# A change to a kernel

A Trainium2 kernel in raw Bass. Each change is traced through the code before it is run; then its result is given, and at the end why.

## The inputs

From the reference program:

~~~python
D_MODEL = 1024
BATCH = 1
SEQ = 512
DEPTH = 1
EPS = 1e-6
SGU_CHUNK = 128
SGU_GROUPS = 8
SGU_WIDTH = D_MODEL
SGU_GROUP_DIM = SGU_WIDTH // SGU_GROUPS
GLA_HEADS = 4
GLA_DK = D_MODEL // 2
GLA_DV = D_MODEL
GLA_HEAD_DK = GLA_DK // GLA_HEADS
GLA_HEAD_DV = GLA_DV // GLA_HEADS
GLA_LOWRANK = 16
GLA_GATE_NORMALIZER = 16.0
GLA_CHUNK = 64
D_FF = -(-(8 * D_MODEL) // (3 * 256)) * 256
IN_SIZES = (SGU_WIDTH, SGU_WIDTH, GLA_DK, GLA_DK, GLA_DV, GLA_DV, GLA_LOWRANK, D_MODEL, D_MODEL)
IN_COLS = 2 * SGU_WIDTH + 2 * GLA_DK + 2 * GLA_DV + GLA_LOWRANK + 2 * D_MODEL
kernel_name = "hybrid_gmlp_gla_gated_merge"
_drawn_inputs = setup_inputs
def setup_inputs(seed: int = 0) -> dict:
    key = jax.random.key(seed)
    ks = jax.random.split(key, 24)
    L = DEPTH
    nrm = jax.random.normal
    def dense(k, fan_in, fan_out):
        return nrm(k, (L, fan_in, fan_out), jnp.float32) * fan_in ** -0.5
    def gain(k, d):
        return 1.0 + 0.05 * nrm(k, (L, d), jnp.float32)
    return {
        "x": nrm(ks[0], (BATCH, SEQ, D_MODEL), jnp.float32),
        "norm1_w": gain(ks[1], D_MODEL),
        "w_in": dense(ks[2], D_MODEL, IN_COLS),
        "b_in": 0.02 * nrm(ks[3], (L, IN_COLS), jnp.float32),
        "sgu_ln_w": gain(ks[4], SGU_WIDTH),
        "sgu_ln_b": 0.02 * nrm(ks[5], (L, SGU_WIDTH), jnp.float32),
        "sgu_w": 0.5 * SGU_CHUNK ** -0.5 * nrm(ks[6], (L, SGU_GROUPS, SGU_CHUNK, SGU_CHUNK), jnp.float32),
        "sgu_b": 1.0 + 0.1 * nrm(ks[7], (L, SGU_GROUPS, SGU_CHUNK), jnp.float32),
        "w_gk2": dense(ks[8], GLA_LOWRANK, GLA_DK),
        "b_gk": 0.1 * nrm(ks[9], (L, GLA_DK), jnp.float32),
        "gla_norm_w": gain(ks[10], GLA_HEAD_DV),
        "w_branch_a": dense(ks[11], SGU_WIDTH, D_MODEL),
        "w_branch_b": dense(ks[12], GLA_DV, D_MODEL),
        "w_out": dense(ks[13], D_MODEL, D_MODEL),
        "norm2_w": gain(ks[14], D_MODEL),
        "w_ffn_gate": dense(ks[15], D_MODEL, D_FF),
        "w_ffn_up": dense(ks[16], D_MODEL, D_FF),
        "w_ffn_down": dense(ks[17], D_FF, D_MODEL),
        "final_norm_w": 1.0 + 0.05 * nrm(ks[18], (D_MODEL,), jnp.float32),
    }
def setup_inputs(seed=0):
    import zlib
    import numpy as np
    out = dict(_drawn_inputs(seed))
    spreads = {}
    factors = {'b_in': 3.514,
     'sgu_ln_w': 8.0,
     'sgu_ln_b': 38.011,
     'b_gk': 4.032,
     'gla_norm_w': 3.379,
     'sgu_b': 2.785,
     'norm2_w': 2.834}
    for name, (base, spread) in spreads.items():
        noise = np.random.default_rng([zlib.crc32(name.encode()), seed]).standard_normal(out[name].shape)
        drawn = base * np.exp(spread * noise) if base else spread * noise
        out[name] = __import__('jax').numpy.asarray(drawn.astype(out[name].dtype))
    for name, factor in factors.items():
        out[name] = (out[name] * factor).astype(out[name].dtype)
    return out
~~~

## The kernel

This version passes the check below. Parts that the changes do not touch are left out, as marked.

~~~python
from contextlib import ExitStack
import numpy as np
import concourse.bass as bass
from concourse import mybir
ALU = mybir.AluOpType
ACT = mybir.ActivationFunctionType
F32 = mybir.dt.float32
F32R = mybir.dt.float32r
BF16 = mybir.dt.bfloat16
U8 = mybir.dt.uint8
P = 128
SEQ = 512
D = 1024
TT = SEQ // P
KD = D // P
HEADS = 4
DK = 128
DV = 256
CHUNK = 64
NCH = SEQ // CHUNK
GROUPS = 8
LOWRANK = 16
DFF = 2816
KF = DFF // P
EPS = 1e-6
GATE_NORM = 16.0
KV_BANKS = (2, 3, 4, 5)
BLK = 2048
HALF = 512
C_U, C_V, C_Q, C_K, C_VG, C_R, C_LR, C_GA, C_GB = 0, 1024, 2048, 2560, 3072, 4096, 5120, 5136, 6160
B_VG = 0
B_QK = 8
B_RU = 12
B_MERGE = 20
B_OUT = 36
B_FFN = 40
FFN_IT = DFF // 256
B_DOWN = B_FFN + 2 * FFN_IT
DOWN_BLKS = KF // 2
N_BLKS = B_DOWN + DOWN_BLKS
K_QK, K_LR, K_R, K_U, K_GA, K_GB, K_BGK, K_GN, K_N1, K_N2, K_END = 0, 8, 9, 17, 25, 33, 41, 45, 47, 55, 63
WARM_UP = 17
KB = 1024
BASE = 16512
def build(nc, x, x_t, wstream, w_lr, cols, vbias, lnw, lnb, sgub, sgu_wt, w_gk2, ident_d, causal_d, finalw, out):
    with ExitStack() as ctx:
        def sb(name, kb, shape, dtype=F32):
            return nc.alloc_sbuf_tensor_at(name, shape, dtype, offset=BASE + int(kb * KB))
        def sem(name):
            return ctx.enter_context(nc.semaphore(name))
        raw = [sb(f"raw{s}", 8 * s, [P, BLK]) for s in range(2)]
        w_hi = [sb(f"w_hi{s}", 16 + 8 * s, [P, BLK], F32R) for s in range(2)]
        w_lo = [sb(f"w_lo{s}", 32 + 8 * s, [P, BLK], F32R) for s in range(2)]
        xt_hi = sb("xt_hi", 48, [P, KD, SEQ], F32R)
        xt_lo = sb("xt_lo", 64, [P, KD, SEQ], F32R)
# ... lines 56 to 62 left out
        ya_lo = sb("ya_lo", 96, [P, KD, SEQ], F32R)
        h = sb("h", 80, [P, TT, D])
        hn = sb("hn", 96, [P, 2, D])
        fw = sb("fw", 108, [P, D])
        xn_in = sb("xn_in", 112, [P, TT, D])
        vbias_bc = sb("vbias_bc", 128, [P, 2, D])
        lnw_bc = sb("lnw_bc", 136, [P, D])
        lnb_bc = sb("lnb_bc", 140, [P, D])
# ... lines 71 to 75 left out
        qk = sb("qk", 144, [P, 2 * HEADS, SEQ])
        yb_hi = sb("yb_hi", 144, [P, KD, SEQ], F32R)
        yb_lo = sb("yb_lo", 160, [P, KD, SEQ], F32R)
        htmp = [sb(f"htmp{s}", 144 + 4 * s, [P, 2, 4, P]) for s in range(2)]
        sq_junk0 = sb("sq_junk0", 190, [P, D])
        sq_junk = sb("sq_junk", 160, [P, D])
        sq_junk2 = sb("sq_junk2", 176, [P, D])
        g = sb("g", 160, [P, HEADS, SEQ])
        cum = sb("cum", 168, [P, NCH, CHUNK])
        rest = sb("rest", 170, [P, NCH, CHUNK])
        expb = sb("expb", 172, [P, NCH, CHUNK])
        ah = [sb(f"ah{s}", 160 + 4 * s, [P, 2, SEQ], F32R) for s in range(2)]
        al = [sb(f"al{s}", 168 + 4 * s, [P, 2, SEQ], F32R) for s in range(2)]
        ken = sb("ken", 176, [P, TT, P])
        osq = sb("osq", 176, [P, SEQ])
        sct = sb("sct", 178, [P, TT, P])
# ... lines 92 to 102 left out
        sg_b = sb("sg_b", 180, [P, 2, SEQ])
        prod_a = sb("prod_a", 184, [P, 2, SEQ])
        prod_b = sb("prod_b", 188, [P, 2, SEQ])
        sil = sb("sil", 176, [P, 2, SEQ])
        sgub_bc = sb("sgub_bc", 197, [P, GROUPS, P])
        swt = sb("swt", 201, [P, GROUPS, P])
        ident = sb("ident", 205, [P, P])
# ... lines 110 to 120 left out
        causal_f = sb("causal_f", 194.5, [P, P])
        bnst = sb("bnst", 194, [P, TT, 2, 6])
        bnag = sb("bnag", 194.25, [P, TT, 2])
        bank = [ctx.enter_context(nc.psum_tensor(f"bank{b}", [P, HALF], F32)) for b in range(8)]
        raw_landed = [sem(f"raw_landed{s}") for s in range(2)]
        first_half_low, second_half_low = sem("first_half_low"), sem("second_half_low")
        hi_ready, lo_ready, block_used = sem("hi_ready"), sem("lo_ready"), sem("block_used")
        x_landed = [sem(f"x_landed{t}") for t in range(TT)]
        xt_landed = [sem(f"xt_landed{q}") for q in range(4)]
# ... lines 130 to 132 left out
        h_landed, fw_landed, lr_landed = sem("h_landed"), sem("fw_landed"), sem("lr_landed")
# ... lines 134 to 140 left out
        turned, turned_w, xt_hi_ready, xt_ready = sem("turned"), sem("turned_w"), sem("xt_hi_ready"), sem("xt_ready")
# ... lines 142 to 160 left out
            sem("branch_done"), sem("branch_free"), sem("prod_ready"), sem("msum_ready"), sem("mg_hi_ready"))
        gate_done, up_done, sil_ready, act_ready = sem("gate_done"), sem("up_done"), sem("sil_ready"), sem("act_ready")
        ah_ready, al_ready = sem("ah_ready"), sem("al_ready")
        first_ms_ready = sem("first_ms_ready")
        h0_low = sem("h0_low")
        y_ready, y_stored = sem("y_ready"), sem("y_stored")
        block = ctx.enter_context(nc.Block())
        def wk(t, s):
            return t[s][:, :].rearrange("p (k n) -> p k n", k=KD)
# ... lines 170 to 172 left out
        def _(sp):
# ... lines 174 to 181 left out
            for t in range(2):
                sp.dma_start(xn_in[:, t, :], x[t * P:(t + 1) * P, :]).then_inc(x_landed[t], 16)
            sp.wait_ge(block0_low, 1)
            with sp.Fori(1, N_BLKS // 2) as i:
                for s in range(2):
                    sp.wait_ge(hi_ready, i * 2 + (s - 1))
                    sp.wait_ge(lo_ready, i * 2 + (s - 1))
                    sp.dma_start(raw[s][:, :], wstream[bass.ds(i * 2 + s, 1)].rearrange("a p n -> (a p) n")
                                 ).then_inc(raw_landed[s], 16)
            sp.wait_ge(hi_ready, N_BLKS - 2)
            sp.wait_ge(lo_ready, N_BLKS - 2)
            sp.dma_start(raw[0][:, :], wstream[N_BLKS - 1]).then_inc(raw_landed[0], 16)
            for t in range(TT - 1):
                sp.wait_ge(y_ready, 2 * t + 2)
                sp.dma_start(out[t * P:(t + 1) * P, :], h[:, t, :]).then_inc(y_stored, 16)
            for hf in range(2):
                sp.wait_ge(y_ready, 2 * TT - 1 + hf)
# ... lines 199 to 202 left out
        def _(pool):
            def low(b, s, landed):
                pool.wait_ge(raw_landed[s], landed)
                pool.wait_ge(hi_ready, b + 1)
                pool.tensor_tensor(w_lo[s][:, :], raw[s][:, :], w_hi[s][:, :], ALU.subtract).then_inc(lo_ready, 1)
            def low_shared(b, s, landed):
                pool.wait_ge(raw_landed[s], landed)
                pool.wait_ge(hi_ready, b + 1)
                pool.tensor_tensor(w_lo[s][:, 0:D], raw[s][:, 0:D], w_hi[s][:, 0:D], ALU.subtract
                                   ).then_inc(first_half_low, 1)
                pool.wait_ge(first_half_low, 1)
                pool.wait_ge(second_half_low, 1)
                pool.sem_inc(lo_ready, 1)
            pool.wait_ge(raw_landed[0], 16)
            pool.wait_ge(hi_ready, 1)
            pool.tensor_tensor(w_lo[0][:, D:BLK], raw[0][:, D:BLK], w_hi[0][:, D:BLK], ALU.subtract).then_inc(lo_ready, 1)
            low(1, 1, 16)
            pool.wait_ge(swt_landed, 16)
# ... lines 221 to 225 left out
            low(B_FFN, 0, 8 * B_FFN + 16)
            for hf in range(2):
                pool.wait_ge(xt_hi_ready, 4 + hf + 1)
                pool.tensor_tensor(xt_lo[:, 4 * hf:4 * hf + 4, 0:P], htmp[0][:, hf],
                                   xt_hi[:, 4 * hf:4 * hf + 4, 0:P], ALU.subtract).then_inc(h0_low, 1)
            low(B_FFN + 1, 1, 8 * B_FFN + 16)
            low_shared(B_FFN + 2, 0, 8 * (B_FFN + 4))
            low(B_FFN + 3, 1, 8 * (B_FFN + 4))
            with pool.Fori(B_FFN // 2 + 2, N_BLKS // 2) as i:
                for s in range(2):
                    low(i * 2 + s, s, i * 16 + 16)
            low(N_BLKS - 1, 0, 16 * (N_BLKS // 2 + 1))
        @block.scalar
        def _(a):
# ... lines 240 to 244 left out
            def high2(b, s, used, n):
                a.wait_ge(used, n)
                high(b, s, (b - s) * 8 + 16)
            def stats(src, t, junk, n0):
                a.activation(junk[:, :], src, ACT.Square, accum_out=ms[:, t:t + 1]).then_inc(sq_sum, 1)
                a.wait_ge(sq_sum, n0 + t + 1)
                a.activation(sd[:, t:t + 1], ms[:, t:t + 1], ACT.Sqrt, bias=eps, scale=1.0 / D).then_inc(sd_ready, 1)
            def split_turned(tmp, t):
                for hf in range(2):
                    a.wait_ge(turned_w, 2 * t + hf + 1)
                    a.activation(xt_hi[:, 4 * hf:4 * hf + 4, t * P:(t + 1) * P], tmp[:, hf], ACT.Copy
                                 ).then_inc(xt_hi_ready, 1)
            def x_high(q):
                a.wait_ge(weighed, 2 * q + 2)
                a.activation(xw_hi[:, 2 * q:2 * q + 2, :], xw[:, 2 * q:2 * q + 2, :], ACT.Copy).then_inc(xw_hi_ready, 1)
            x_high(0)
            a.wait_ge(first_half_landed, 16)
# ... lines 262 to 372 left out
                                 ).then_inc(mg_hi_ready, 1)
            a.wait_ge(branch_done, 2 * KD)
            a.dma_start(h[:, :, :], x.rearrange("(t p) n -> p t n", p=P)).then_inc(h_landed, 16)
            a.dma_start(fw[:, :], finalw.partition_broadcast(P)).then_inc(fw_landed, 16)
            for j in range(3):
                high2(B_OUT + 2 + j, j % 2, block_used, 6 + j + 1)
            a.activation(warm[0], eps, ACT.Sqrt)
            def stats_h(t):
                a.wait_ge(acc_free, 24 + 2 * t + 2)
                stats(h[:, t, :], t, sq_junk, TT)
            def normalise_h(t):
                a.wait_ge(rstd_ready, TT + t + 1)
                if t >= 2:
                    a.wait_ge(turned, 2 * (t - 1))
                a.activation(hn[:, t % 2, :], h[:, t, :], ACT.Identity, scale=rstd[:, t:t + 1]).then_inc(norm_ready, 1)
            stats_h(0)
            normalise_h(0)
            stats_h(1)
            normalise_h(1)
            split_turned(htmp[0], 0)
            split_turned(htmp[1], 1)
            high2(B_FFN + 1, 1, acc_done, 24)
            stats_h(2)
            normalise_h(2)
            stats_h(3)
            normalise_h(3)
            split_turned(htmp[0], 2)
            split_turned(htmp[1], 3)
            def gates(i, first=False):
                for t in range(2):
                    a.wait_ge(gate_done, i * 2 + (t + 1))
                    if not first:
                        a.wait_ge(act_ready, i * 2 + (t - 1))
                    a.activation(sil[:, t, :], bank[t][:, :], ACT.Silu).then_inc(sil_ready, 1)
                high2(i * 2 + (B_FFN + 2), 0, gate_done, i * 2 + 2)
                high2(i * 2 + (B_FFN + 3), 1, up_done, i * 2 + 2)
            def act_high(m, s):
                a.activation(ah[s][:, :, :], act[:, bass.ds(m * 2, 2), :], ACT.Copy).then_inc(ah_ready, 1)
            gates(0, True)
            a.wait_ge(act_ready, 2)
            act_high(0, 0)
            with a.Fori(1, FFN_IT) as i:
                gates(i)
            act_high(1, 1)
            high2(B_DOWN + 2, 0, block_used, 9 + 1)
            a.wait_ge(act_ready, KF)
            act_high(2, 0)
            with a.Fori(0, 4) as i:
                for s in range(2):
# ... lines 422 to 437 left out
        def _(v):
# ... lines 439 to 441 left out
            v.wait_ge(keep_set, 1)
            v.memset(keep[:, :].rearrange("p (c t) -> p c t", t=CHUNK)[:, :, 0:1], 0.0).then_inc(keep_set, 1)
            v.wait_ge(par_landed, 16)
            def weigh_turned(tmp, t):
                for hf in range(2):
                    n = 2 * t + hf
                    v.wait_ge(turned, n + 1)
                    if t == 2:
                        v.wait_ge(h0_low, hf + 1)
                    elif t == 3:
                        v.wait_ge(xt_ready, 4 + hf + 1)
                    w = par[:, K_N2 + 4 * hf:K_N2 + 4 * hf + 4].unsqueeze(2).broadcast_to([P, 4, P])
                    v.tensor_tensor(tmp[:, hf], bank[2 * t + hf][:, :].rearrange("p (k t) -> p k t", k=4), w, ALU.mult
                                    ).then_inc(turned_w, 1)
            def low_turned(tmp, t):
                for hf in range(2):
                    v.wait_ge(xt_hi_ready, 4 + 2 * t + hf + 1)
                    v.tensor_tensor(xt_lo[:, 4 * hf:4 * hf + 4, t * P:(t + 1) * P], tmp[:, hf],
                                    xt_hi[:, 4 * hf:4 * hf + 4, t * P:(t + 1) * P], ALU.subtract).then_inc(xt_ready, 1)
            def low_second_half(b, s, landed):
                v.wait_ge(raw_landed[s], landed)
                v.wait_ge(hi_ready, b + 1)
                v.tensor_tensor(w_lo[s][:, D:BLK], raw[s][:, D:BLK], w_hi[s][:, D:BLK], ALU.subtract
                                ).then_inc(second_half_low, 1)
            for q in range(4):
                v.wait_ge(xt_landed[q], 16)
                for k in (2 * q, 2 * q + 1):
# ... lines 469 to 625 left out
            def residual(t, n0):
                for hf in range(2):
                    v.wait_ge(acc_done, n0 + 2 * t + hf + 1)
                    hs = h[:, t, hf * HALF:(hf + 1) * HALF]
                    v.tensor_tensor(hs, bank[2 * t + hf][:, :], hs, ALU.add).then_inc(acc_free, 1)
            v.wait_ge(h_landed, 16)
            def rstd_h(t):
                v.wait_ge(sd_ready, TT + t + 1)
                v.reciprocal(rstd[:, t:t + 1], sd[:, t:t + 1]).then_inc(rstd_ready, 1)
            residual(0, 16)
            rstd_h(0)
            residual(1, 16)
            rstd_h(1)
            weigh_turned(htmp[0], 0)
            residual(2, 16)
            weigh_turned(htmp[1], 1)
            low_turned(htmp[1], 1)
            rstd_h(2)
            residual(3, 16)
            rstd_h(3)
            weigh_turned(htmp[0], 2)
            low_turned(htmp[0], 2)
            weigh_turned(htmp[1], 3)
            low_turned(htmp[1], 3)
            def gated(i):
                for t in range(2):
                    v.wait_ge(sil_ready, i * 2 + (t + 1))
                    v.wait_ge(up_done, i * 2 + (t + 1))
                    v.tensor_tensor(act[:, bass.ds(i * 2 + t, 1), :], bank[2 + t][:, :].unsqueeze(1),
                                    sil[:, t:t + 1, :], ALU.mult).then_inc(act_ready, 1)
            def act_low(m, s):
                v.wait_ge(ah_ready, m + 1)
                v.tensor_tensor(al[s][:, :, :], act[:, bass.ds(m * 2, 2), :], ah[s][:, :, :], ALU.subtract
                                ).then_inc(al_ready, 1)
            low_second_half(B_FFN + 2, 0, 8 * (B_FFN + 4))
            gated(0)
            act_low(0, 0)
            with v.Fori(1, FFN_IT) as i:
                gated(i)
            act_low(1, 1)
            act_low(2, 0)
            with v.Fori(0, 4) as i:
                for s in range(2):
                    act_low(i * 2 + (3 + s), 1 - s)
# ... lines 670 to 687 left out
        def _(pe):
# ... lines 689 to 695 left out
            def arrived(b):
                pe.wait_ge(hi_ready, b + 1)
                pe.wait_ge(lo_ready, b + 1)
            def tile_T(dst, wh, wl, t, rh, rl, ts=slice(0, SEQ)):
                cs = slice(t * P, (t + 1) * P)
                for k in range(KD):
                    pe.matmul(dst, wh[:, k, cs], rh[:, k, ts], start=(k == 0), stop=False)
                    pe.matmul(dst, wh[:, k, cs], rl[:, k, ts], start=False, stop=False)
                    last = pe.matmul(dst, wl[:, k, cs], rh[:, k, ts], start=False, stop=(k == KD - 1))
                return last
            def block_N(s, lh, ll, first, last, before=None, between=None, order=range(TT)):
                wh, wl = wn(w_hi, s), wn(w_lo, s)
                for t in order:
                    if before is not None:
                        before(t)
                    for hf in range(2):
                        cs = slice(hf * HALF, (hf + 1) * HALF)
                        for k in range(2):
                            ts = slice(t * P, (t + 1) * P)
                            dst = bank[2 * t + hf][:, :]
                            pe.matmul(dst, lh[:, k, ts], wh[:, k, cs], start=(first and k == 0), stop=False)
                            pe.matmul(dst, lh[:, k, ts], wl[:, k, cs], start=False, stop=False)
                            mm = pe.matmul(dst, ll[:, k, ts], wh[:, k, cs], start=False, stop=(last and k == 1))
                        if last:
                            mm.then_inc(acc_done, 1)
                        if between is not None and hf == 0:
                            between(t)
                if not last:
                    mm.then_inc(block_used, 1)
# ... lines 725 to 755 left out
                def free(t):
                    if b == 4:
                        pe.wait_ge(acc_free, 8 + 2 * t + 2)
                        if t == 0:
                            pe.wait_ge(row_ready, 1)
# ... lines 761 to 886 left out
                tile_T(bank[t][:, s1], wk(w_hi, 0), wk(w_lo, 0), t, xt_hi, xt_lo, s1).then_inc(gate_done, 1)
            for t in range(2):
                tile_T(bank[2 + t][:, s1], wk(w_hi, 1), wk(w_lo, 1), t, xt_hi, xt_lo, s1).then_inc(up_done, 1)
            with pe.Fori(1, FFN_IT) as i:
                arrived(i * 2 + B_FFN)
                for t in range(2):
                    pe.wait_ge(sil_ready, i * 2 + (t - 1))
                    tile_T(bank[t][:, :], wk(w_hi, 0), wk(w_lo, 0), t, xt_hi, xt_lo).then_inc(gate_done, 1)
                arrived(i * 2 + (B_FFN + 1))
                for t in range(2):
                    pe.wait_ge(act_ready, i * 2 + (t - 1))
                    tile_T(bank[2 + t][:, :], wk(w_hi, 1), wk(w_lo, 1), t, xt_hi, xt_lo).then_inc(up_done, 1)
            def down(m, s, first=False, last=False):
                arrived(m + B_DOWN)
                pe.wait_ge(al_ready, m + 1)
                def free(t):
                    if first and t == 0:
                        pe.wait_ge(sil_ready, KF)
                    if first and t == 1:
                        pe.wait_ge(act_ready, KF)
                block_N(s, ah[s], al[s], first, last, free)
            down(0, 0, first=True)
            with pe.Fori(0, 4) as i:
# ... lines 910 to 913 left out
def _t_block(w, c0):
    return w[:, c0:c0 + 256].reshape(KD, P, 256).transpose(1, 0, 2).reshape(P, BLK)
# ... lines 916 to 928 left out
def kernel(x, norm1_w, w_in, b_in, sgu_ln_w, sgu_ln_b, sgu_w, sgu_b, w_gk2, b_gk, gla_norm_w,
# ... lines 930 to 970 left out
    aps = {k: nc.dram_tensor(k, a.shape, mybir.dt.from_np(a.dtype), kind="ExternalInput").ap() for k, a in arrays.items()}
    aps["out"] = nc.dram_tensor("out", (SEQ, D), F32, kind="ExternalOutput").ap()
# ... lines 973 to 976 left out
~~~

## The check

Each version is built for the chip and then run in the instruction-level simulator with its race detector on. The run must end, and the outputs must be finite and agree with the reference within bounds. A version can fail by a data race, a semaphore race, a deadlock, NaN or inf, wrong values, a read of memory that it has not written, or a refusal by the build. The simulator fills memory that was never written with NaN and refuses most reads of bytes that still belong to an earlier tile.

## Change 1, to the kernel above

~~~diff
--- before.py
+++ after.py
@@ -35,9 +35,12 @@
 B_OUT = 36
 B_FFN = 40
 FFN_IT = DFF // 256
-B_DOWN = B_FFN + 2 * FFN_IT
+PAIRS = FFN_IT - 1
+HT = SEQ // 2
 DOWN_BLKS = KF // 2
+B_DOWN = B_FFN + 2
 N_BLKS = B_DOWN + DOWN_BLKS
+SKIPPED = 2 * PAIRS
 K_QK, K_LR, K_R, K_U, K_GA, K_GB, K_BGK, K_GN, K_N1, K_N2, K_END = 0, 8, 9, 17, 25, 33, 41, 45, 47, 55, 63
 WARM_UP = 17
 KB = 1024
@@ -63,7 +66,12 @@
         ya_lo = sb("ya_lo", 96, [P, KD, SEQ], F32R)
         h = sb("h", 80, [P, TT, D])
         hn = sb("hn", 96, [P, 2, D])
+        cq = sb("cq", 96, [P, 4, 2, HT])
+        silp = sb("silp", 104, [P, 4, HT])
         fw = sb("fw", 108, [P, D])
+        p1 = sb("p1", 108, [P, 2 * HT])
+        u2 = sb("u2", 110, [P, 2 * HT])
+        u3 = sb("u3", 205, [P, 2 * HT])
         xn_in = sb("xn_in", 112, [P, TT, D])
         vbias_bc = sb("vbias_bc", 128, [P, 2, D])
         lnw_bc = sb("lnw_bc", 136, [P, D])
@@ -76,7 +84,14 @@
         qk = sb("qk", 144, [P, 2 * HEADS, SEQ])
         yb_hi = sb("yb_hi", 144, [P, KD, SEQ], F32R)
         yb_lo = sb("yb_lo", 160, [P, KD, SEQ], F32R)
-        htmp = [sb(f"htmp{s}", 144 + 4 * s, [P, 2, 4, P]) for s in range(2)]
+        hx = sb("hx", 140, [P, KD, SEQ])
+        tf = [sb(f"tf{n}", 124 + 4 * n, [P, 4, HT]) for n in range(4)]
+        tb_hi = [sb(f"tb_hi{n}", 156 + 8 * n, [P, 4, HT], F32R) for n in range(3)]
+        tb_lo = [sb(f"tb_lo{n}", 160 + 8 * n, [P, 4, HT], F32R) for n in range(3)]
+        wp = sb("wp", 0, [P, 2, KD, 2 * P])
+        SLOT = {"A11": 181, "S1": 189, "S2": 197, "S3": 16, "A12": 32, "A22": 24, "S4": 40}
+        op_hi = {n: sb(f"{n}_hi", kb, [P, 2, 4, P], F32R) for n, kb in SLOT.items()}
+        op_lo = {n: sb(f"{n}_lo", kb + 4, [P, 2, 4, P], F32R) for n, kb in SLOT.items()}
         sq_junk0 = sb("sq_junk0", 190, [P, D])
         sq_junk = sb("sq_junk", 160, [P, D])
         sq_junk2 = sb("sq_junk2", 176, [P, D])
@@ -84,8 +99,8 @@
         cum = sb("cum", 168, [P, NCH, CHUNK])
         rest = sb("rest", 170, [P, NCH, CHUNK])
         expb = sb("expb", 172, [P, NCH, CHUNK])
-        ah = [sb(f"ah{s}", 160 + 4 * s, [P, 2, SEQ], F32R) for s in range(2)]
-        al = [sb(f"al{s}", 168 + 4 * s, [P, 2, SEQ], F32R) for s in range(2)]
+        ah = [sb(f"ah{s}", 181 + 4 * s, [P, 2, SEQ], F32R) for s in range(2)]
+        al = [sb(f"al{s}", 189 + 4 * s, [P, 2, SEQ], F32R) for s in range(2)]
         ken = sb("ken", 176, [P, TT, P])
         osq = sb("osq", 176, [P, SEQ])
         sct = sb("sct", 178, [P, TT, P])
@@ -103,7 +118,7 @@
         sg_b = sb("sg_b", 180, [P, 2, SEQ])
         prod_a = sb("prod_a", 184, [P, 2, SEQ])
         prod_b = sb("prod_b", 188, [P, 2, SEQ])
-        sil = sb("sil", 176, [P, 2, SEQ])
+        sil = sb("sil", 104, [P, 2, SEQ])
         sgub_bc = sb("sgub_bc", 197, [P, GROUPS, P])
         swt = sb("swt", 201, [P, GROUPS, P])
         ident = sb("ident", 205, [P, P])
@@ -121,9 +136,11 @@
         causal_f = sb("causal_f", 194.5, [P, P])
         bnst = sb("bnst", 194, [P, TT, 2, 6])
         bnag = sb("bnag", 194.25, [P, TT, 2])
-        bank = [ctx.enter_context(nc.psum_tensor(f"bank{b}", [P, HALF], F32)) for b in range(8)]
+        acc = ctx.enter_context(nc.psum_tensor("acc", [P, 8, HALF], F32))
+        bank = [acc[:, b, :] for b in range(8)]
+        chain = acc[:, 4:6, :].rearrange("p a (k n) -> p a k n", k=4)
+        diff = acc[:, 6:8, :].rearrange("p a (k n) -> p a k n", k=4)
         raw_landed = [sem(f"raw_landed{s}") for s in range(2)]
-        first_half_low, second_half_low = sem("first_half_low"), sem("second_half_low")
         hi_ready, lo_ready, block_used = sem("hi_ready"), sem("lo_ready"), sem("block_used")
         x_landed = [sem(f"x_landed{t}") for t in range(TT)]
         xt_landed = [sem(f"xt_landed{q}") for q in range(4)]
@@ -161,6 +178,11 @@
             sem("branch_done"), sem("branch_free"), sem("prod_ready"), sem("msum_ready"), sem("mg_hi_ready"))
         gate_done, up_done, sil_ready, act_ready = sem("gate_done"), sem("up_done"), sem("sil_ready"), sem("act_ready")
         ah_ready, al_ready = sem("ah_ready"), sem("al_ready")
+        k1_landed, k2_landed, a21_copied = sem("k1_landed"), sem("k2_landed"), sem("a21_copied")
+        s_formed, op_high, s_low, plain_low = sem("s_formed"), sem("op_high"), sem("s_low"), sem("plain_low")
+        t_formed, t_high, t_low = sem("t_formed"), sem("t_high"), sem("t_low")
+        product_done, taken, joined = sem("product_done"), sem("taken"), sem("joined")
+        silp_ready, pair_ready = sem("silp_ready"), sem("pair_ready")
         first_ms_ready = sem("first_ms_ready")
         h0_low = sem("h0_low")
         y_ready, y_stored = sem("y_ready"), sem("y_stored")
@@ -182,15 +204,43 @@
             for t in range(2):
                 sp.dma_start(xn_in[:, t, :], x[t * P:(t + 1) * P, :]).then_inc(x_landed[t], 16)
             sp.wait_ge(block0_low, 1)
-            with sp.Fori(1, N_BLKS // 2) as i:
+            with sp.Fori(1, B_DOWN // 2) as i:
                 for s in range(2):
                     sp.wait_ge(hi_ready, i * 2 + (s - 1))
                     sp.wait_ge(lo_ready, i * 2 + (s - 1))
                     sp.dma_start(raw[s][:, :], wstream[bass.ds(i * 2 + s, 1)].rearrange("a p n -> (a p) n")
                                  ).then_inc(raw_landed[s], 16)
+            def pair_half(src, hf, landed):
+                ks = slice(4 * hf, 4 * hf + 4)
+                sp.dma_start(wp[:, :, ks, :], src.rearrange("a p (k n) -> p a k n", k=KD)[:, :, ks, :]
+                             ).then_inc(landed, 16)
+            sp.wait_ge(hi_ready, B_DOWN)
+            sp.wait_ge(lo_ready, B_DOWN)
+            pair_half(wstream[B_DOWN:B_DOWN + 2], 0, k1_landed)
+            pair_half(wstream[B_DOWN:B_DOWN + 2], 1, k2_landed)
+            with sp.Fori(1, PAIRS) as i:
+                sp.wait_ge(op_high, i * 7 + (1 - 7))
+                sp.wait_ge(plain_low, i * 3 + (1 - 3))
+                sp.wait_ge(s_formed, i * 4 + (3 - 4))
+                pair_half(wstream[bass.ds(i * 2 + B_DOWN, 2)], 0, k1_landed)
+                sp.wait_ge(op_high, i * 7 + (6 - 7))
+                sp.wait_ge(plain_low, i * 3)
+                sp.wait_ge(s_formed, i * 4)
+                pair_half(wstream[bass.ds(i * 2 + B_DOWN, 2)], 1, k2_landed)
+            sp.wait_ge(op_high, PAIRS * 7 - 1)
+            sp.wait_ge(plain_low, PAIRS * 3)
+            sp.wait_ge(s_formed, PAIRS * 4)
+            for s in range(2):
+                sp.dma_start(raw[s][:, :], wstream[B_DOWN + SKIPPED + s]).then_inc(raw_landed[s], 16)
+            with sp.Fori(B_DOWN // 2 + 1, N_BLKS // 2) as i:
+                for s in range(2):
+                    sp.wait_ge(hi_ready, i * 2 + (s - 1))
+                    sp.wait_ge(lo_ready, i * 2 + (s - 1))
+                    sp.dma_start(raw[s][:, :], wstream[bass.ds(i * 2 + (SKIPPED + s), 1)].rearrange("a p n -> (a p) n")
+                                 ).then_inc(raw_landed[s], 16)
             sp.wait_ge(hi_ready, N_BLKS - 2)
             sp.wait_ge(lo_ready, N_BLKS - 2)
-            sp.dma_start(raw[0][:, :], wstream[N_BLKS - 1]).then_inc(raw_landed[0], 16)
+            sp.dma_start(raw[0][:, :], wstream[N_BLKS + SKIPPED - 1]).then_inc(raw_landed[0], 16)
             for t in range(TT - 1):
                 sp.wait_ge(y_ready, 2 * t + 2)
                 sp.dma_start(out[t * P:(t + 1) * P, :], h[:, t, :]).then_inc(y_stored, 16)
@@ -205,14 +255,6 @@
                 pool.wait_ge(raw_landed[s], landed)
                 pool.wait_ge(hi_ready, b + 1)
                 pool.tensor_tensor(w_lo[s][:, :], raw[s][:, :], w_hi[s][:, :], ALU.subtract).then_inc(lo_ready, 1)
-            def low_shared(b, s, landed):
-                pool.wait_ge(raw_landed[s], landed)
-                pool.wait_ge(hi_ready, b + 1)
-                pool.tensor_tensor(w_lo[s][:, 0:D], raw[s][:, 0:D], w_hi[s][:, 0:D], ALU.subtract
-                                   ).then_inc(first_half_low, 1)
-                pool.wait_ge(first_half_low, 1)
-                pool.wait_ge(second_half_low, 1)
-                pool.sem_inc(lo_ready, 1)
             pool.wait_ge(raw_landed[0], 16)
             pool.wait_ge(hi_ready, 1)
             pool.tensor_tensor(w_lo[0][:, D:BLK], raw[0][:, D:BLK], w_hi[0][:, D:BLK], ALU.subtract).then_inc(lo_ready, 1)
@@ -226,12 +268,37 @@
             low(B_FFN, 0, 8 * B_FFN + 16)
             for hf in range(2):
                 pool.wait_ge(xt_hi_ready, 4 + hf + 1)
-                pool.tensor_tensor(xt_lo[:, 4 * hf:4 * hf + 4, 0:P], htmp[0][:, hf],
+                pool.tensor_tensor(xt_lo[:, 4 * hf:4 * hf + 4, 0:P], hx[:, 4 * hf:4 * hf + 4, 0:P],
                                    xt_hi[:, 4 * hf:4 * hf + 4, 0:P], ALU.subtract).then_inc(h0_low, 1)
             low(B_FFN + 1, 1, 8 * B_FFN + 16)
-            low_shared(B_FFN + 2, 0, 8 * (B_FFN + 4))
-            low(B_FFN + 3, 1, 8 * (B_FFN + 4))
-            with pool.Fori(B_FFN // 2 + 2, N_BLKS // 2) as i:
+            def plain(name, ks, cs, high):
+                pool.wait_ge(op_high, high)
+                pool.tensor_tensor(op_lo[name][:, :, :, :], wp[:, :, ks, cs], op_hi[name][:, :, :, :], ALU.subtract
+                                   ).then_inc(plain_low, 1)
+            def a11_low(high):
+                plain("A11", slice(0, 4), slice(0, P), high)
+            def a12_a22_low(high12, high22):
+                plain("A12", slice(4, 8), slice(0, P), high12)
+                plain("A22", slice(4, 8), slice(P, 2 * P), high22)
+            def gated_pair(p, n):
+                pool.wait_ge(silp_ready, n)
+                pool.tensor_tensor(act[:, bass.ds(p * 2, 2), :].rearrange("p a (h t) -> p (a h) t", h=2),
+                                   silp[:, :, :], cq[:, :, 1, :], ALU.mult).then_inc(pair_ready, 1)
+            a11_low(1)
+            a12_a22_low(5, 6)
+            a11_low(7 + 1)
+            a12_a22_low(7 + 5, 7 + 6)
+            with pool.Fori(2, PAIRS) as p:
+                gated_pair(p - 1, p - 1)
+                a11_low(p * 7 + 1)
+                a12_a22_low(p * 7 + 5, p * 7 + 6)
+            gated_pair(PAIRS - 1, PAIRS - 1)
+            pool.wait_ge(product_done, 7 * PAIRS - 2)
+            low(B_DOWN, 0, 8 * B_DOWN + 16)
+            gated_pair(PAIRS, PAIRS)
+            pool.wait_ge(product_done, 7 * PAIRS)
+            low(B_DOWN + 1, 1, 8 * B_DOWN + 16)
+            with pool.Fori(B_DOWN // 2 + 1, N_BLKS // 2) as i:
                 for s in range(2):
                     low(i * 2 + s, s, i * 16 + 16)
             low(N_BLKS - 1, 0, 16 * (N_BLKS // 2 + 1))
@@ -249,11 +316,11 @@
                 a.activation(junk[:, :], src, ACT.Square, accum_out=ms[:, t:t + 1]).then_inc(sq_sum, 1)
                 a.wait_ge(sq_sum, n0 + t + 1)
                 a.activation(sd[:, t:t + 1], ms[:, t:t + 1], ACT.Sqrt, bias=eps, scale=1.0 / D).then_inc(sd_ready, 1)
-            def split_turned(tmp, t):
+            def split_turned(t):
                 for hf in range(2):
                     a.wait_ge(turned_w, 2 * t + hf + 1)
-                    a.activation(xt_hi[:, 4 * hf:4 * hf + 4, t * P:(t + 1) * P], tmp[:, hf], ACT.Copy
-                                 ).then_inc(xt_hi_ready, 1)
+                    ks, ts = slice(4 * hf, 4 * hf + 4), slice(t * P, (t + 1) * P)
+                    a.activation(xt_hi[:, ks, ts], hx[:, ks, ts], ACT.Copy).then_inc(xt_hi_ready, 1)
             def x_high(q):
                 a.wait_ge(weighed, 2 * q + 2)
                 a.activation(xw_hi[:, 2 * q:2 * q + 2, :], xw[:, 2 * q:2 * q + 2, :], ACT.Copy).then_inc(xw_hi_ready, 1)
@@ -373,7 +440,6 @@
                                  ).then_inc(mg_hi_ready, 1)
             a.wait_ge(branch_done, 2 * KD)
             a.dma_start(h[:, :, :], x.rearrange("(t p) n -> p t n", p=P)).then_inc(h_landed, 16)
-            a.dma_start(fw[:, :], finalw.partition_broadcast(P)).then_inc(fw_landed, 16)
             for j in range(3):
                 high2(B_OUT + 2 + j, j % 2, block_used, 6 + j + 1)
             a.activation(warm[0], eps, ACT.Sqrt)
@@ -389,33 +455,98 @@
             normalise_h(0)
             stats_h(1)
             normalise_h(1)
-            split_turned(htmp[0], 0)
-            split_turned(htmp[1], 1)
+            split_turned(0)
+            split_turned(1)
             high2(B_FFN + 1, 1, acc_done, 24)
             stats_h(2)
             normalise_h(2)
             stats_h(3)
             normalise_h(3)
-            split_turned(htmp[0], 2)
-            split_turned(htmp[1], 3)
-            def gates(i, first=False):
-                for t in range(2):
-                    a.wait_ge(gate_done, i * 2 + (t + 1))
-                    if not first:
-                        a.wait_ge(act_ready, i * 2 + (t - 1))
-                    a.activation(sil[:, t, :], bank[t][:, :], ACT.Silu).then_inc(sil_ready, 1)
-                high2(i * 2 + (B_FFN + 2), 0, gate_done, i * 2 + 2)
-                high2(i * 2 + (B_FFN + 3), 1, up_done, i * 2 + 2)
+            split_turned(2)
+            split_turned(3)
+            def t_split(n, dst):
+                a.wait_ge(t_formed, n + 1)
+                a.activation(dst, tf[n][:, :, :], ACT.Copy).then_inc(t_high, 1)
+            def a21_copy(landed):
+                a.wait_ge(k1_landed, landed)
+                a.activation(diff, wp[:, :, 0:4, P:2 * P], ACT.Copy).then_inc(a21_copied, 1)
+            def plain_high(name, ks, cs, landed, n):
+                a.wait_ge(landed, n)
+                a.activation(op_hi[name][:, :, :, :], wp[:, :, ks, cs], ACT.Copy).then_inc(op_high, 1)
+            def s_high(name, src, formed):
+                a.wait_ge(s_formed, formed)
+                a.activation(op_hi[name][:, :, :, :], src, ACT.Copy).then_inc(op_high, 1)
+            def gate(t):
+                a.wait_ge(gate_done, t + 1)
+                a.activation(sil[:, t, :], bank[t][:, :], ACT.Silu).then_inc(sil_ready, 1)
+            a21_copy(16)
+            t_split(0, tb_hi[0][:, :, :])
+            plain_high("A11", slice(0, 4), slice(0, P), k1_landed, 16)
+            s_high("S1", chain, 1)
+            t_split(1, tb_hi[1][:, :, :])
+            t_split(2, tb_hi[2][:, :, :])
+            gate(0)
+            gate(1)
+            s_high("S2", chain, 2)
+            a.wait_ge(up_done, 2)
+            s_high("S3", diff, 3)
+            plain_high("A12", slice(4, 8), slice(0, P), k2_landed, 16)
+            t_split(3, xt_hi[:, 0:4, HT:SEQ])
+            plain_high("A22", slice(4, 8), slice(P, 2 * P), k2_landed, 16)
+            s_high("S4", chain, 4)
+            def pair_silu(n):
+                a.wait_ge(joined, n * 5)
+                a.activation(silp[:, :, :], cq[:, :, 0, :], ACT.Silu).then_inc(silp_ready, 1)
+            def take_p1(p, first=False):
+                a.wait_ge(product_done, p * 7 + (1 - 7))
+                if not first:
+                    a.wait_ge(joined, p * 5 + (1 - 10))
+                a.activation(p1[:, :], bank[0][:, :], ACT.Copy).then_inc(taken, 1)
+            def take_c11(p, first=False):
+                a.wait_ge(product_done, p * 7 + (5 - 7))
+                if not first:
+                    a.wait_ge(pair_ready, p - 1)
+                a.activation(cq[:, 0, :, :], bank[0][:, :].rearrange("p (g t) -> p g t", g=2), ACT.Copy).then_inc(taken, 1)
+            def pair(p, first=False):
+                if not first:
+                    a.wait_ge(product_done, p * 7 - 7)
+                    s_high("S4", chain, p * 4)
+                a.wait_ge(s_low, p * 4 - 1)
+                a21_copy(p * 16 + 16)
+                if not first:
+                    pair_silu(p - 1)
+                take_p1(p, first)
+                plain_high("A11", slice(0, 4), slice(0, P), k1_landed, p * 16 + 16)
+                a.wait_ge(product_done, p * 7 + (2 - 7))
+                s_high("S1", chain, p * 4 + 1)
+                a.wait_ge(product_done, p * 7 + (3 - 7))
+                s_high("S2", chain, p * 4 + 2)
+                a.wait_ge(product_done, p * 7 + (4 - 7))
+                s_high("S3", diff, p * 4 + 3)
+                take_c11(p, first)
+                plain_high("A12", slice(4, 8), slice(0, P), k2_landed, p * 16 + 16)
+                a.wait_ge(product_done, p * 7 + (6 - 7))
+                plain_high("A22", slice(4, 8), slice(P, 2 * P), k2_landed, p * 16 + 16)
             def act_high(m, s):
                 a.activation(ah[s][:, :, :], act[:, bass.ds(m * 2, 2), :], ACT.Copy).then_inc(ah_ready, 1)
-            gates(0, True)
+            pair(1, True)
+            with a.Fori(2, PAIRS) as p:
+                pair(p)
+            a.wait_ge(product_done, PAIRS * 7 - 7)
+            s_high("S4", chain, PAIRS * 4)
+            pair_silu(PAIRS - 1)
+            take_p1(PAIRS)
             a.wait_ge(act_ready, 2)
             act_high(0, 0)
-            with a.Fori(1, FFN_IT) as i:
-                gates(i)
+            a.wait_ge(pair_ready, 1)
             act_high(1, 1)
+            high2(B_DOWN, 0, product_done, PAIRS * 7 - 3)
+            take_c11(PAIRS)
+            high2(B_DOWN + 1, 1, product_done, PAIRS * 7 - 1)
+            pair_silu(PAIRS)
+            a.wait_ge(pair_ready, PAIRS)
+            a.dma_start(fw[:, :], finalw.partition_broadcast(P)).then_inc(fw_landed, 16)
             high2(B_DOWN + 2, 0, block_used, 9 + 1)
-            a.wait_ge(act_ready, KF)
             act_high(2, 0)
             with a.Fori(0, 4) as i:
                 for s in range(2):
@@ -442,27 +573,19 @@
             v.wait_ge(keep_set, 1)
             v.memset(keep[:, :].rearrange("p (c t) -> p c t", t=CHUNK)[:, :, 0:1], 0.0).then_inc(keep_set, 1)
             v.wait_ge(par_landed, 16)
-            def weigh_turned(tmp, t):
+            def weigh_turned(t):
                 for hf in range(2):
                     n = 2 * t + hf
                     v.wait_ge(turned, n + 1)
-                    if t == 2:
-                        v.wait_ge(h0_low, hf + 1)
-                    elif t == 3:
-                        v.wait_ge(xt_ready, 4 + hf + 1)
+                    ks = slice(4 * hf, 4 * hf + 4)
                     w = par[:, K_N2 + 4 * hf:K_N2 + 4 * hf + 4].unsqueeze(2).broadcast_to([P, 4, P])
-                    v.tensor_tensor(tmp[:, hf], bank[2 * t + hf][:, :].rearrange("p (k t) -> p k t", k=4), w, ALU.mult
+                    v.tensor_tensor(hx[:, ks, t * P:(t + 1) * P], bank[2 * t + hf][:, :].rearrange("p (k t) -> p k t", k=4), w, ALU.mult
                                     ).then_inc(turned_w, 1)
-            def low_turned(tmp, t):
+            def low_turned(t):
                 for hf in range(2):
                     v.wait_ge(xt_hi_ready, 4 + 2 * t + hf + 1)
-                    v.tensor_tensor(xt_lo[:, 4 * hf:4 * hf + 4, t * P:(t + 1) * P], tmp[:, hf],
-                                    xt_hi[:, 4 * hf:4 * hf + 4, t * P:(t + 1) * P], ALU.subtract).then_inc(xt_ready, 1)
-            def low_second_half(b, s, landed):
-                v.wait_ge(raw_landed[s], landed)
-                v.wait_ge(hi_ready, b + 1)
-                v.tensor_tensor(w_lo[s][:, D:BLK], raw[s][:, D:BLK], w_hi[s][:, D:BLK], ALU.subtract
-                                ).then_inc(second_half_low, 1)
+                    ks, ts = slice(4 * hf, 4 * hf + 4), slice(t * P, (t + 1) * P)
+                    v.tensor_tensor(xt_lo[:, ks, ts], hx[:, ks, ts], xt_hi[:, ks, ts], ALU.subtract).then_inc(xt_ready, 1)
             for q in range(4):
                 v.wait_ge(xt_landed[q], 16)
                 for k in (2 * q, 2 * q + 1):
@@ -636,33 +759,119 @@
             rstd_h(0)
             residual(1, 16)
             rstd_h(1)
-            weigh_turned(htmp[0], 0)
+            weigh_turned(0)
             residual(2, 16)
-            weigh_turned(htmp[1], 1)
-            low_turned(htmp[1], 1)
+            weigh_turned(1)
+            low_turned(1)
             rstd_h(2)
             residual(3, 16)
             rstd_h(3)
-            weigh_turned(htmp[0], 2)
-            low_turned(htmp[0], 2)
-            weigh_turned(htmp[1], 3)
-            low_turned(htmp[1], 3)
-            def gated(i):
-                for t in range(2):
-                    v.wait_ge(sil_ready, i * 2 + (t + 1))
-                    v.wait_ge(up_done, i * 2 + (t + 1))
-                    v.tensor_tensor(act[:, bass.ds(i * 2 + t, 1), :], bank[2 + t][:, :].unsqueeze(1),
-                                    sil[:, t:t + 1, :], ALU.mult).then_inc(act_ready, 1)
+            weigh_turned(2)
+            low_turned(2)
+            weigh_turned(3)
+            low_turned(3)
+            b11, b12 = hx[:, 0:4, 0:HT], hx[:, 0:4, HT:SEQ]
+            b21, b22 = hx[:, 4:8, 0:HT], hx[:, 4:8, HT:SEQ]
+            def t_low_of(n, dst, high):
+                v.wait_ge(t_high, n + 1)
+                v.tensor_tensor(dst, tf[n][:, :, :], high, ALU.subtract).then_inc(t_low, 1)
+            a11, a12 = wp[:, :, 0:4, 0:P], wp[:, :, 4:8, 0:P]
+            a22 = wp[:, :, 4:8, P:2 * P]
+            def form_s1(landed, copied):
+                v.wait_ge(a21_copied, copied)
+                v.wait_ge(k2_landed, landed)
+                v.tensor_tensor(chain, diff, a22, ALU.add).then_inc(s_formed, 1)
+            def form_s2():
+                v.tensor_tensor(chain, chain, a11, ALU.subtract).then_inc(s_formed, 1)
+            def form_s3():
+                v.tensor_tensor(diff, a11, diff, ALU.subtract).then_inc(s_formed, 1)
+            def form_s4():
+                v.tensor_tensor(chain, a12, chain, ALU.subtract).then_inc(s_formed, 1)
+            def s_low_of(name, src, high):
+                v.wait_ge(op_high, high)
+                v.tensor_tensor(op_lo[name][:, :, :, :], src, op_hi[name][:, :, :, :], ALU.subtract).then_inc(s_low, 1)
+            v.wait_ge(turned_w, 2 * TT)
+            v.tensor_tensor(tf[0][:, :, :], b12, b11, ALU.subtract).then_inc(t_formed, 1)
+            form_s1(16, 1)
+            v.wait_ge(t_formed, 1)
+            v.tensor_tensor(tf[1][:, :, :], b22, tf[0][:, :, :], ALU.subtract).then_inc(t_formed, 1)
+            v.tensor_tensor(tf[2][:, :, :], b22, b12, ALU.subtract).then_inc(t_formed, 1)
+            t_low_of(0, tb_lo[0][:, :, :], tb_hi[0][:, :, :])
+            s_low_of("S1", chain, 2)
+            v.wait_ge(s_low, 1)
+            form_s2()
+            v.wait_ge(t_formed, 2)
+            v.tensor_tensor(tf[3][:, :, :], b21, tf[1][:, :, :], ALU.subtract).then_inc(t_formed, 1)
+            t_low_of(1, tb_lo[1][:, :, :], tb_hi[1][:, :, :])
+            t_low_of(2, tb_lo[2][:, :, :], tb_hi[2][:, :, :])
+            form_s3()
+            for t in range(2):
+                v.wait_ge(sil_ready, t + 1)
+                v.wait_ge(up_done, t + 1)
+                v.tensor_tensor(act[:, t, :], bank[2 + t][:, :], sil[:, t, :], ALU.mult).then_inc(act_ready, 1)
+            s_low_of("S2", chain, 3)
+            s_low_of("S3", diff, 4)
+            v.wait_ge(s_low, 2)
+            form_s4()
+            t_low_of(3, xt_lo[:, 0:4, HT:SEQ], xt_hi[:, 0:4, HT:SEQ])
+            s_low_of("S4", chain, 7)
+            def join_u2(p):
+                v.wait_ge(product_done, p * 7 + (3 - 7))
+                v.wait_ge(taken, p * 2 - 1)
+                v.tensor_tensor(u2[:, :], bank[1][:, :], p1[:, :], ALU.add).then_inc(joined, 1)
+            def join_u3(p):
+                v.wait_ge(product_done, p * 7 + (4 - 7))
+                v.wait_ge(joined, p * 5 + (1 - 5))
+                v.tensor_tensor(u3[:, :], bank[3][:, :], u2[:, :], ALU.add).then_inc(joined, 1)
+            def quarter(n, b, u):
+                return v.tensor_tensor(cq[:, n, :, :], bank[b][:, :].rearrange("p (g t) -> p g t", g=2),
+                                       u[:, :].rearrange("p (g t) -> p g t", g=2), ALU.add)
+            def join_c22(p, first=False):
+                if not first:
+                    v.wait_ge(pair_ready, p - 1)
+                v.wait_ge(joined, p * 5 + (2 - 5))
+                quarter(3, 2, u3).then_inc(joined, 1)
+            def join_c21(p):
+                v.wait_ge(product_done, p * 7 + (6 - 7))
+                quarter(2, 3, u2).then_inc(joined, 1)
+            def join_c12(p):
+                v.wait_ge(product_done, p * 7)
+                quarter(1, 2, u2).then_inc(joined, 1)
+            def pair(p, first=False):
+                if not first:
+                    join_c12(p - 1)
+                    s_low_of("S4", chain, p * 7)
+                v.wait_ge(s_low, p * 4)
+                form_s1(p * 16 + 16, p + 1)
+                s_low_of("S1", chain, p * 7 + 2)
+                v.wait_ge(s_low, p * 4 + 1)
+                form_s2()
+                form_s3()
+                join_u2(p)
+                s_low_of("S2", chain, p * 7 + 3)
+                join_u3(p)
+                join_c22(p, first)
+                s_low_of("S3", diff, p * 7 + 4)
+                v.wait_ge(s_low, p * 4 + 2)
+                form_s4()
+                join_c21(p)
             def act_low(m, s):
                 v.wait_ge(ah_ready, m + 1)
                 v.tensor_tensor(al[s][:, :, :], act[:, bass.ds(m * 2, 2), :], ah[s][:, :, :], ALU.subtract
                                 ).then_inc(al_ready, 1)
-            low_second_half(B_FFN + 2, 0, 8 * (B_FFN + 4))
-            gated(0)
+            pair(1, True)
+            with v.Fori(2, PAIRS) as p:
+                pair(p)
+            join_c12(PAIRS - 1)
+            s_low_of("S4", chain, PAIRS * 7)
+            v.wait_ge(product_done, PAIRS * 7 - 5)
             act_low(0, 0)
-            with v.Fori(1, FFN_IT) as i:
-                gated(i)
+            join_u2(PAIRS)
+            join_u3(PAIRS)
+            join_c22(PAIRS)
             act_low(1, 1)
+            join_c21(PAIRS)
+            join_c12(PAIRS)
             act_low(2, 0)
             with v.Fori(0, 4) as i:
                 for s in range(2):
@@ -887,23 +1096,69 @@
                 tile_T(bank[t][:, s1], wk(w_hi, 0), wk(w_lo, 0), t, xt_hi, xt_lo, s1).then_inc(gate_done, 1)
             for t in range(2):
                 tile_T(bank[2 + t][:, s1], wk(w_hi, 1), wk(w_lo, 1), t, xt_hi, xt_lo, s1).then_inc(up_done, 1)
-            with pe.Fori(1, FFN_IT) as i:
-                arrived(i * 2 + B_FFN)
-                for t in range(2):
-                    pe.wait_ge(sil_ready, i * 2 + (t - 1))
-                    tile_T(bank[t][:, :], wk(w_hi, 0), wk(w_lo, 0), t, xt_hi, xt_lo).then_inc(gate_done, 1)
-                arrived(i * 2 + (B_FFN + 1))
-                for t in range(2):
-                    pe.wait_ge(act_ready, i * 2 + (t - 1))
-                    tile_T(bank[2 + t][:, :], wk(w_hi, 1), wk(w_lo, 1), t, xt_hi, xt_lo).then_inc(up_done, 1)
+            x11 = (xt_hi[:, 0:4, 0:HT], xt_lo[:, 0:4, 0:HT])
+            x21 = (xt_hi[:, 4:8, 0:HT], xt_lo[:, 4:8, 0:HT])
+            x22 = (xt_hi[:, 4:8, HT:SEQ], xt_lo[:, 4:8, HT:SEQ])
+            t1, t2, t3 = ((tb_hi[n], tb_lo[n]) for n in range(3))
+            t4 = (xt_hi[:, 0:4, HT:SEQ], xt_lo[:, 0:4, HT:SEQ])
+            def product(name, x, b, start):
+                wh, wl = op_hi[name], op_lo[name]
+                for g in range(2):
+                    dst = bank[b][:, g * HT:(g + 1) * HT]
+                    for k in range(4):
+                        pe.matmul(dst, wh[:, g, k, :], x[0][:, k, :], start=(start and g == 0 and k == 0), stop=False,
+                                  skip_group_check=True)
+                        pe.matmul(dst, wh[:, g, k, :], x[1][:, k, :], start=False, stop=False, skip_group_check=True)
+                        mm = pe.matmul(dst, wl[:, g, k, :], x[0][:, k, :], start=False, stop=(k == 3),
+                                       skip_group_check=True)
+                mm.then_inc(product_done, 1)
+            def pair(p, first=False):
+                pe.wait_ge(op_high, p * 7 + (1 - 7))
+                pe.wait_ge(plain_low, p * 3 + (1 - 3))
+                if first:
+                    pe.wait_ge(sil_ready, 1)
+                else:
+                    pe.wait_ge(taken, p * 2 - 2)
+                product("A11", x11, 0, True)
+                pe.wait_ge(s_low, p * 4 + (1 - 4))
+                if first:
+                    pe.wait_ge(t_low, 1)
+                    pe.wait_ge(act_ready, 1)
+                else:
+                    pe.wait_ge(joined, p * 5 - 5)
+                product("S1", t1, 2, True)
+                pe.wait_ge(s_low, p * 4 + (2 - 4))
+                if first:
+                    pe.wait_ge(t_low, 2)
+                    pe.wait_ge(sil_ready, 2)
+                product("S2", t2, 1, True)
+                pe.wait_ge(s_low, p * 4 + (3 - 4))
+                if first:
+                    pe.wait_ge(t_low, 3)
+                    pe.wait_ge(act_ready, 2)
+                product("S3", t3, 3, True)
+                pe.wait_ge(plain_low, p * 3 - 1)
+                pe.wait_ge(taken, p * 2 - 1)
+                product("A12", x21, 0, False)
+                pe.wait_ge(plain_low, p * 3)
+                pe.wait_ge(joined, p * 5 + (2 - 5))
+                if first:
+                    pe.wait_ge(t_low, 4)
+                product("A22", t4, 3, False)
+                pe.wait_ge(s_low, p * 4)
+                pe.wait_ge(joined, p * 5 + (3 - 5))
+                product("S4", x22, 2, False)
+            pair(1, True)
+            with pe.Fori(2, PAIRS + 1) as p:
+                pair(p)
             def down(m, s, first=False, last=False):
                 arrived(m + B_DOWN)
                 pe.wait_ge(al_ready, m + 1)
                 def free(t):
                     if first and t == 0:
-                        pe.wait_ge(sil_ready, KF)
+                        pe.wait_ge(taken, 2 * PAIRS)
                     if first and t == 1:
-                        pe.wait_ge(act_ready, KF)
+                        pe.wait_ge(joined, 5 * PAIRS)
                 block_N(s, ah[s], al[s], first, last, free)
             down(0, 0, first=True)
             with pe.Fori(0, 4) as i:
~~~

### Trace

1. Hunks in order.
 - Constants: PAIRS=10, B_DOWN=42, N_BLKS=53, SKIPPED=20.
 - SBUF (KB): cq 96–104, silp/sil 104–108, p1 108–110, u2 110–112, u3 205–207, tf 124–140, hx 140–156, tb 156–180, wp 0–16. Operand slots lie over w_hi/w_lo and 181–205; ah/al are at 181–197.
 - PSUM: one `acc`, with `chain` = banks 4–5 and `diff` = banks 6–7. New semaphores are added.
 - SP: pair loads in halves, then down blocks.
 - Pool: plain low parts and gated pairs; `low_shared` removed.
 - ACT: hx splits, high parts, `take_*`, `pair_silu`; the fw DMA moves.
 - Vector: S/T sums and joins. PE: seven products per pair.

2. Algebra. With S1=A21+A22, S2=S1−A11, S3=A11−A21, S4=A12−S2, T1=B12−B11, T2=B22−T1, T3=B22−B12 and tf[3]=B21−T2:
 - bank 0 = A11·B11+A12·B21 = C11.
 - u2 = A11·B11+S2·T2 and u3 = u2+S3·T3.
 - C22 = u3+S1·T1, read before S4 is added to bank 2. C12 = u2+bank 2.
 - C21 = u2+bank 3, where the sign of tf[3] supplies the minus.
 The quarters 0..3 match `"p a (h t) -> p (a h) t"`. The values are right.

3. PSUM flags. `start=(start and g == 0 and k == 0)` clears the bank's bits once. The g=1 columns then overwrite, and A12, A22 and S4 accumulate with start False. This agrees with the Trainium skill's account that clearing covers the whole bank and quadrants.

4. Operand legality. Each Vector sum reads one PSUM tensor: `diff, a22`, `chain, a11`, `a12, chain`, `bank[1], p1`. Pool touches only wp, op, silp, cq, act, hx and xt, all SBUF. PSUM writes from Vector and ACT are F32. All legal.

5. SP counts. Fori(1,21) loads blocks 2..41. Pair reload i=1 waits op_high 1, plain_low 1, s_formed 3 for the first half, then 6, 3, 4 for the second. At i=9 these are 57, 25, 35 and 62, 27, 36. A11, A21 and S3 are thus consumed before half 0 is replaced, and A12, A22 and S4 before half 1. The tail waits 69, 30, 40. Block 42 is row 62, i=22..25 gives rows 64..71, and the last row is 72. `raw_landed[0]` reaches 352 at block 42, equal to 8*42+16.

6. Are operand slots overwritten while PE reads? ACT rewrites A11 after product 7p−6, S1 after 7p−5, S2 after 7p−4, S3 after 7p−3, A12 after 7p−2, A22 after 7p−1 and S4 after 7p. Product order is A11, S1, S2, S3, A12, A22, S4, so each matches. Low writers wait on op_high, which follows. For the first pair, S3, A12, A22 and S4 replace w_hi/w_lo after `a.wait_ge(up_done, 2)`; that line also protects xt_hi before T4 is written.

7. Banks 0–3. At p=2, A11 waits taken 2; S1 waits joined 5, which also covers banks 1 and 3. A12 waits taken 3, A22 joined 7, S4 joined 8. Pair 1 uses sil_ready and act_ready instead. Down waits taken 20 and joined 50. Banks 4–7 are settled because PE waited s_low 40.

8. Deadlock, pair 1. ACT's a21_copy(32) needs SP's 1, 1, 3, all in the preamble. Vector's form_s1 needs k2 at 32, from 6, 3, 4. ACT S1 needs product 2, which PE issues from preamble operands. Vector's join_u2 needs product 3 and taken 1, then u3 needs 4 and c21 needs 6. Every producer is ahead. The tail too: act_high(0,0) needs product 64, high2(42) needs 67, Pool low(42) needs 68, and gated_pair(10) needs silp 10. No cycle.

9. Aliases. hx is written by token block after `turned`, and the t=0 writes reach 140–144 and 152–156, which htmp did not. The placements of mg and act, and the small tensors near 205.5, are in omitted lines and are not judged. fw moves behind pair_ready 10, after the last reads of p1 and u2 (joined 50 precedes pair_silu(10)). u3 replaces ident after the turns, since product_done follows them. The top of u3 is 16512+207*1024 = 228480 bytes, below 229376.

10. Removed blocks. `low_shared` and `low_second_half` go together with both half semaphores. The htmp reuse waits (`h0_low`, `xt_ready`) go because hx gives every t its own columns. PE's tile waits on xt are partly omitted.

11. Vector against itself. u3 reading u2 waits joined 5p−4, c22 reading u3 waits 5p−3, tf[3] reading tf[1] waits t_formed 2. form_s2 waits s_low 4p+1. join_u2 overwrites u2 after product 7p−4, which PE issued only after joined 5p−5. All covered.

12. ACT against itself: does `pair_silu` see C11? `take_c11(p)` writes `cq[:, 0, :, :]` and increments taken to 2p. `pair_silu(p)` reads `cq[:, :, 0, :]`, including quarter 0, and waits only `joined, n * 5`. For p=1, joined 5 comes from Vector's join_c12(1), after product 7. PE's S4 for pair 1 needs s_low 4 and joined 3; neither needs taken 2. So joined 5 says nothing of take_c11(1).

13. Does another wait close it? Between them ACT runs A12 high, A22 high, S4 high and a21_copy. Their waits are:
 - k2 32, from op_high 6;
 - product 6 and product 7;
 - s_formed 8, from s_low 6, thus op_high 10;
 - s_low 7, from op_high 11;
 - k1 48, from op_high 8, plain_low 4 and s_formed 7.
 op_high 11 is S3, issued before take_c11(1). The first consumer of taken 2 is PE's A11 of pair 2, and its product 8 is awaited by `take_p1(2)`, issued after pair_silu(1). Nothing observes take_c11 or any later ACT instruction in time.

14. Last trip: take_c11(10), then high2(43), then pair_silu(10) on joined 50. PE's S4 of pair 10 needs joined 48 and s_low 40, again not taken 20. The same gap, with one instruction between.

15. Is ACT order enough? The Trainium skill calls ACT's queue strict FIFO, yet warns that consecutive same-engine instructions without a semaphore can read stale data, including a ScalarE accumulator result used as the next operand. It measured one intervening Vector op removing that case, so the four intervening ACT ops make stale data unlikely in practice. Ordering for the detector is another matter: `a.wait_ge(sq_sum, n0 + t + 1)` guards the same kind of ACT dependency here.

16. Weighing. Algebra, counts, slots and progress hold. The remaining fault is the read of cq quarter 0 by `pair_silu`, unordered with `take_c11` on every trip. A data race is the likeliest failure, first at pair 1. A pass remains possible if the detector accepts ACT program order here.

Verdict before the run: it fails with a data race (chance of passing: 40 in 100).

### Result

The version failed with a data race.

~~~text
RaceCondition: Single-core race (core 0)
READ(cq_67) without proper synchronization with prior op WRITE(cq_67) which is Activation instruction #216, but this READ is only synchronized with Activation instructions through #215.
Prior Instruction I-868 : ACT Activation wait:S[product_done]>=5 out=[dt.float32@cq_67_set:[[2048, 128], [1, 512]]] in=[dt.float32@acc_set:[[4096, 128], [1, 512]], 0, 1, 0] func=ActivationFunctionType.Copy  update:S[taken]++1
Current Instruction I-902 : ACT Activation wait:S[joined]>=R[Activation_tmp_899] out=[dt.float32@silp_68_set:[[1024, 128], [1, 1024]]] in=[dt.float32@cq_67_set:[[2048, 128], [512, 4], [1, 256]], 0, 1, 0] func=ActivationFunctionType.Silu  update:S[silp_ready]++1
~~~

## Trying a fix

Steps 12 and 13 found this fault. Prior I-868 is `take_c11`, ACT #216, waiting product_done 5 and raising `taken`; current I-902 is `pair_silu`, synchronized with ACT only through #215. `pair_silu` must await `taken` at 2n; its single definition also covers step 14's last trip.

~~~diff
--- before.py
+++ after.py
@@ -497,4 +497,5 @@
             def pair_silu(n):
                 a.wait_ge(joined, n * 5)
+                a.wait_ge(taken, n * 2)
                 a.activation(silp[:, :, :], cq[:, :, 0, :], ACT.Silu).then_inc(silp_ready, 1)
             def take_p1(p, first=False):
~~~

`take_p1(n)` and `take_c11(n)` bring `taken` to 2n, and both precede `pair_silu(n)` on ACT, so the added wait cannot deadlock. The next increment, `take_p1(n + 1)`, is issued after that wait, so the count stays unambiguous. Pool's read of quarter 1 is ordered through `silp_ready`. The remaining risk is a second fault later in the run, in the tail or in aliases on left-out lines; the printed counts of the tail hold. Chance of passing: 80 in 100.

The patched version passed the check.

The run confirms that the added wait cures the fault on every trip and that no second one shows; the patched version was not run on a chip. It removes nothing of the change and only makes `pair_silu` await the copy it reads. Waiting for `taken` 2p in `join_c12(p)` would also order it. The forecast's "quarter 1" is false: Pool reads `cq[:, :, 1, :]`, the second column group of all four quarters.

## Why change 1 failed

The checker's rule decides the case: a read needs a wait that covers the write, and on one engine too a wait or an explicit drain; program order is not enough. Before the change the Silu read only banks that PE had written, behind `gate_done`, so ACT read nothing there that it had itself stored.

Harm on a chip is unclear. The Trainium skill calls ACT's queue strict FIFO, yet reports stale same-engine reads between adjacent unsynchronised instructions; here four ACT instructions intervene for pairs 1 to 8, three for pair 9, and one call of `high` for pair 10.

The trace in hindsight. The trace's verdict was right, and steps 12 and 13 decided it; the patched version bears them out. Step 4's "only" for Pool leaves out `raw`, `w_hi` and `w_lo`, which `low` uses and which are SBUF too; its "Each Vector sum reads one PSUM tensor" leaves out the T sums, which read none. Step 14's second place is the same gap; the patched version closes it with `taken` 20. Its "one instruction between" leans on `high`, which is left out. Step 15's doubt whether ACT program order suffices is settled for the checker: it does not. Its "unlikely in practice" for the chip stays a guess, since the measured intervening operation was on Vector, and its four intervening operations are those of pairs 1 to 8 only.

To carry over. When a new consumer reads a buffer filled by several engines, list every writer, the reader's own engine included, and find for each a wait (for the reader's own engine a wait or an explicit drain) that covers that writer's completion; a count raised by another engine's compute instruction covers only that engine's own compute up to the increment and what it had itself waited for.
